# A change to a kernel

A Trainium2 kernel in Tile. Each change is traced through the code before it is run; then its result is given, and at the end why.

## The inputs

From the reference program:

~~~python
D_MODEL = 1024
BATCH = 1
SEQ = 256
DEPTH = 2
MLA_HEADS = 4
MLA_NOPE = 128
MLA_ROPE = 64
MLA_V = 128
MLA_Q_RANK = 384
MLA_KV_RANK = 256
ROPE_THETA = 10000.0
DIFF_HEADS = 4
DIFF_QK = 64
DIFF_V = 2 * DIFF_QK
MIX_WIDTH = MLA_HEADS * MLA_V + DIFF_HEADS * DIFF_V
IN_SIZES = (MLA_Q_RANK, MLA_KV_RANK, MLA_ROPE,
            DIFF_HEADS * 2 * DIFF_QK, DIFF_HEADS * 2 * DIFF_QK, DIFF_HEADS * DIFF_V)
IN_COLS = MLA_Q_RANK + MLA_KV_RANK + MLA_ROPE + 3 * DIFF_HEADS * 2 * DIFF_QK
NUM_BUCKETS = 32
MAX_DISTANCE = 128
D_FF_DENSE = 2816
N_EXPERTS = 8
TOP_K = 2
D_FF_EXPERT = 3584
N_DENSE = (DEPTH + 1) // 2
N_MOE = DEPTH // 2
DN_ALPHA = (2 * DEPTH) ** 0.25
DN_BETA = (8 * DEPTH) ** -0.25
BLOCK_Q = 128
kernel_name = "hybrid_mla_diffattn_deepnorm_moe"
_drawn_inputs = setup_inputs
def setup_inputs(seed: int = 0) -> dict:
    key = jax.random.key(seed)
    ks = jax.random.split(key, 24)
    def nrm(k, shape, scale):
        return jax.random.normal(k, shape, jnp.float32) * scale
    col_scale = jnp.concatenate([jnp.ones((IN_COLS - DIFF_HEADS * DIFF_V,), jnp.float32),
                                 jnp.full((DIFF_HEADS * DIFF_V,), DN_BETA, jnp.float32)])
    return {
        "x": nrm(ks[0], (BATCH, SEQ, D_MODEL), 1.0),
        "rel_bias": nrm(ks[1], (NUM_BUCKETS, DIFF_HEADS), 0.5),
        "w_in": nrm(ks[2], (DEPTH, D_MODEL, IN_COLS), D_MODEL ** -0.5) * col_scale,
        "mla_q_norm": 1.0 + nrm(ks[3], (DEPTH, MLA_Q_RANK), 0.02),
        "mla_kv_norm": 1.0 + nrm(ks[4], (DEPTH, MLA_KV_RANK), 0.02),
        "mla_w_uq": nrm(ks[5], (DEPTH, MLA_Q_RANK, MLA_HEADS * (MLA_NOPE + MLA_ROPE)), MLA_Q_RANK ** -0.5),
        "mla_w_uk": nrm(ks[6], (DEPTH, MLA_KV_RANK, MLA_HEADS * MLA_NOPE), MLA_KV_RANK ** -0.5),
        "mla_w_uv": nrm(ks[7], (DEPTH, MLA_KV_RANK, MLA_HEADS * MLA_V), MLA_KV_RANK ** -0.5 * DN_BETA),
        "diff_lambda": nrm(ks[8], (DEPTH, 4, DIFF_QK), 0.1),
        "diff_norm": 1.0 + nrm(ks[9], (DEPTH, DIFF_V), 0.02),
        "w_o": nrm(ks[10], (DEPTH, MIX_WIDTH, D_MODEL), MIX_WIDTH ** -0.5 * DN_BETA),
        "ln1_g": 1.0 + nrm(ks[11], (DEPTH, D_MODEL), 0.02),
        "ln1_b": nrm(ks[12], (DEPTH, D_MODEL), 0.02),
        "ln2_g": 1.0 + nrm(ks[13], (DEPTH, D_MODEL), 0.02),
        "ln2_b": nrm(ks[14], (DEPTH, D_MODEL), 0.02),
        "ffn_w_gate": nrm(ks[15], (N_DENSE, D_MODEL, D_FF_DENSE), D_MODEL ** -0.5 * DN_BETA),
        "ffn_w_up": nrm(ks[16], (N_DENSE, D_MODEL, D_FF_DENSE), D_MODEL ** -0.5 * DN_BETA),
        "ffn_w_down": nrm(ks[17], (N_DENSE, D_FF_DENSE, D_MODEL), D_FF_DENSE ** -0.5 * DN_BETA),
        "moe_router": nrm(ks[18], (N_MOE, D_MODEL, N_EXPERTS), D_MODEL ** -0.5),
        "moe_w_gate": nrm(ks[19], (N_MOE, N_EXPERTS, D_MODEL, D_FF_EXPERT), D_MODEL ** -0.5 * DN_BETA),
        "moe_w_up": nrm(ks[20], (N_MOE, N_EXPERTS, D_MODEL, D_FF_EXPERT), D_MODEL ** -0.5 * DN_BETA),
        "moe_w_down": nrm(ks[21], (N_MOE, N_EXPERTS, D_FF_EXPERT, D_MODEL), D_FF_EXPERT ** -0.5 * DN_BETA),
    }
def setup_inputs(seed=0):
    import zlib
    import numpy as np
    out = dict(_drawn_inputs(seed))
    spreads = {}
    factors = {'mla_q_norm': 8.0, 'mla_kv_norm': 8.0, 'diff_lambda': 4.604, 'diff_norm': 8.0}
    for name, (base, spread) in spreads.items():
        noise = np.random.default_rng([zlib.crc32(name.encode()), seed]).standard_normal(out[name].shape)
        drawn = base * np.exp(spread * noise) if base else spread * noise
        out[name] = __import__('jax').numpy.asarray(drawn.astype(out[name].dtype))
    for name, factor in factors.items():
        out[name] = (out[name] * factor).astype(out[name].dtype)
    return out
~~~

## The kernel

This version passes the check below. Parts that the changes do not touch are left out, as marked.

~~~python
import math
from contextlib import ExitStack, nullcontext
import numpy as np
import concourse.bass as bass
import concourse.bacc as bacc
import concourse.tile as tile
from concourse import mybir
from concourse.bass_utils import run_bass_kernel_spmd
from concourse.masks import make_identity
F32 = mybir.dt.float32
F32R = mybir.dt.float32r
BF16 = mybir.dt.bfloat16
I32 = mybir.dt.int32
AF = mybir.ActivationFunctionType
ALU = mybir.AluOpType
AX = mybir.AxisListType
PSUM = bass.MemoryType.PSUM
DRAM = bass.MemoryType.DRAM
P = 128
S = 256
D = 1024
KD = D // P
DEPTH = 2
HEADS = 4
NOPE, ROPE = 128, 64
QR, KVR = 384, 256
FF = 2816
E = 8
FE = 3584
RAW, RAW2 = 4, 2
ORDER = [3, 0, 1, 4, 5, 6, 7, 2]
BOUNDS = [32, 64, 96, 128, 160]
NBUCKET = 32
MAXDIST = 128
ALPHA = (2 * DEPTH) ** 0.25
NEG = -1.0e30
C_KV, C_KR, C_DQ, C_DK, C_DV = 384, 640, 704, 1216, 1728
_INS = ['x', 'rel_bias', 'w_in', 'mla_q_norm', 'mla_kv_norm', 'mla_w_uq', 'mla_w_uk', 'mla_w_uv',
# ... lines 39 to 57 left out
def bcast(ap, n=P):
    return bass.AP(tensor=ap.tensor, offset=ap.offset, ap=[[0, n]] + [list(d) for d in ap.ap])
class Route:
    def __init__(self, nc, a, pool, n_experts):
        self.nc, self.pool, self.n = nc, pool, n_experts
        gp, dve = nc.gpsimd, nc.vector
        self.rt = pool.tile([P, KD, E], F32, name="rt")
        self.rt_dram = a['moe_router'][0].rearrange("(k p) e -> p k e", p=P)
        self.iota = pool.tile([P, S], BF16, name="iota")
        gp.iota(self.iota, pattern=[[1, S]], base=0, channel_multiplier=0, allow_small_or_imprecise_dtypes=True)
        self.oh = pool.tile([P, 2, P], F32, name="oh")
    def fetch(self):
        self.nc.gpsimd.dma_start(self.rt, self.rt_dram)
    def logits(self, ps_pool, xT, ident, tmp):
        nc, gp, self.tmp = self.nc, self.nc.gpsimd, tmp
        dve, act, pe = nc.vector, nc.scalar, nc.tensor
        self.tri = tmp.tile([P, 2, P], BF16, name="tri")
# ... lines 75 to 77 left out
        self.low = tmp.tile([P, E, E], F32, name="low")
# ... lines 79 to 81 left out
        rh = tmp.tile([P, KD, E], F32R, name="rth")
        rl = tmp.tile([P, KD, E], F32R, name="rtl")
        act.activation(rh, self.rt, AF.Copy)
        dve.tensor_sub(rl, self.rt, rh.bitcast(F32))
        ps = ps_pool.tile([P, 512], F32, name="tr")
# ... lines 87 to 91 left out
        lt = tmp.tile([E, S], F32, name="lt")
        dve.tensor_copy(lt, ps[:E, :S])
        tp = ps_pool.tile([P, 512], F32, name="tr")
        for t in range(2):
            pe.transpose(tp[:, t * E:(t + 1) * E], lt[:, t * P:(t + 1) * P], ident[:E, :E])
        self.lg = tmp.tile([P, 2, E], F32, name="lg")
        dve.tensor_copy(self.lg.rearrange("p t e -> p (t e)"), tp[:, :2 * E])
    def choose(self):
        pool, dve, lg = self.pool, self.nc.vector, self.lg
        cmp = self.tmp.tile([P, 2, E, E], F32, name="cmp")
        eq = self.tmp.tile([P, 2, E, E], F32, name="eq")
        rank = self.tmp.tile([P, 2, E], F32, name="rank")
        self.maskf = pool.tile([P, 2, E], F32, name="maskf")
        self.maskb = pool.tile([P, 2, E], BF16, name="maskb")
# ... lines 106 to 116 left out
    def places(self, ps_pool):
        nc, pool, tri, maskb, lg = self.nc, self.pool, self.tri, self.maskb, self.lg
        dve, act, pe = nc.vector, nc.scalar, nc.tensor
        ps = ps_pool.tile([P, 512], F32, name="tr")
# ... lines 121 to 125 left out
        self.pos = pool.tile([P, 2, E], F32, name="pos")
        dve.tensor_copy(self.pos.rearrange("p t e -> p (t e)"), ps[:, :2 * E])
        kf = self.tmp.tile([P, E], F32, name="kf")
        self.kind = pool.tile([P, E], I32, name="kind")
# ... lines 130 to 134 left out
        nv = self.tmp.tile([P, 4], F32, name="nv")
        self.gate = gate = pool.tile([P, 2, E], F32, name="gate")
# ... lines 137 to 144 left out
    def kinds(self):
        return [self.nc.values_load(self.kind[0:1, e:e + 1], min_val=0, max_val=len(BOUNDS)) for e in range(self.n)]
def body(ctx, nc, tc, a, out, n_experts=E):
    sync, act, dve, pool, pe = nc.sync, nc.scalar, nc.vector, nc.gpsimd, nc.tensor
    const = ctx.enter_context(tc.tile_pool(name="const", bufs=1))
    raw = ctx.enter_context(tc.tile_pool(name="raw", bufs=RAW))
    dram = ctx.enter_context(tc.tile_pool(name="dram", bufs=1, space=DRAM))
    ident = const.tile([P, P], F32, name="ident")
    make_identity(nc, ident)
    neghalf = const.tile([P, 8], F32, name="neghalf")
    pool.memset(neghalf, -0.5)
    x_sb = const.tile([P, 2, D], F32, name="x_sb")
    def load(ap, src):
        sync.dma_start(ap, src)
        return ap
    def piece(src, parts=1):
        k, n = src.shape[1], src.shape[2]
        t = raw.tile([P, 4096], F32, name="piece")
        v = t[:, :k * n].rearrange("p (a b) -> p a b", b=n)
        for i in range(parts):
            ks = slice(i * k // parts, (i + 1) * k // parts)
            load(v[:, ks], src[:, ks])
        return v
    def rows(ap):
        return ap.rearrange("(k p) f -> p k f", p=P)
    ps_acc = ctx.enter_context(tc.tile_pool(name="ps_acc", bufs=4, space=PSUM))
    ps_mm = ctx.enter_context(tc.tile_pool(name="ps_mm", bufs=2, space=PSUM))
    ps_tr = ctx.enter_context(tc.tile_pool(name="ps_tr", bufs=2, space=PSUM))
    hd = const.tile([P, 2, 512], F32, name="hd")
    route = Route(nc, a, const, n_experts)
    attn = ExitStack()
    units = attn.enter_context(tc.tile_pool(name="units", bufs=1))
    pre = attn.enter_context(tc.tile_pool(name="pre", bufs=1))
    edge = ctx.enter_context(tc.tile_pool(name="edge", bufs=1, side="right"))
    with tc.tile_pool(name="split", bufs=4, side="right") as sp, \
            tc.tile_pool(name="work", bufs=1, side="right") as wk:
        for t in range(2):
            load(x_sb[:, t], a['x'][0, t * P:(t + 1) * P])
        rope = pre.tile([P, 2, 2, 32], F32, name="rope")
        buck = pre.tile([NBUCKET + 1, 2 * S], F32, name="cT0")
        relb = pre.tile([NBUCKET + 1, HEADS], F32, name="relb")
        lamp = pre.tile([P, DEPTH, 4, 64], F32, name="aT1")
        gq = pre.tile([P, DEPTH, 3], F32, name="gq")
        gkv = pre.tile([P, DEPTH, 2], F32, name="gkv")
        gd = pre.tile([P, DEPTH], F32, name="gd")
        bias = pre.tile([P, HEADS, S], F32, name="bias")
        mask = pre.tile([P, S], F32, name="mask")
        neglam = pre.tile([P, DEPTH], F32, name="neglam")
# ... lines 193 to 196 left out
        def small_operands():
            sync.dma_start(relb[:NBUCKET], a['rel_bias'])
            sync.dma_start(buck, a['c_bucket'])
            sync.dma_start(lamp, bcast(a['diff_lambda']))
            sync.dma_start(rope, a['c_rope'].rearrange("(t p) c d -> p t c d", p=P))
            with nc.allow_non_contiguous_dma(reason="a few hundred norm weights"):
                sync.dma_start(gq, a['mla_q_norm'].rearrange("l (k p) -> p l k", p=P))
                sync.dma_start(gkv, a['mla_kv_norm'].rearrange("l (k p) -> p l k", p=P))
                sync.dma_start(gd, a['diff_norm'].rearrange("l p -> p l"))
        def bias_tables():
            tabp = ps_tr.tile([P, 512], F32, name="tr")
            pe.matmul(tabp[:HEADS], relb, buck, start=True, stop=True)
            tab = pre.tile([HEADS, 2 * S], F32, name="cT1")
            dve.tensor_copy(tab, tabp[:HEADS])
            tabd = dram.tile([HEADS, 2 * S], F32, name="tabd")
            pool.dma_start(tabd, tab)
            shifted = pre.tile([P, HEADS, S], F32, name="aT0")
            pool.dma_start(shifted, bass.AP(tensor=tabd.tensor, offset=tabd.offset,
                                            ap=[[1, P], [2 * S, HEADS], [1, S]]))
            return shifted
        def bias_flipped(shifted):
            flip = pre.tile([P, P], F32, name="do")
# ... lines 219 to 221 left out
            for hp in range(2):
                fl = ps_tr.tile([P, 512], F32, name="tr")
# ... lines 224 to 226 left out
            lam = wk.tile([P, DEPTH, 2], F32, name="ss")
            lprod = pre.tile([P, DEPTH * 2, 64], F32, name="ropet")
# ... lines 229 to 238 left out
        def split_into(h, lo, src, after=None):
            hi = act.activation(h, src, AF.Copy)
            with tc.issue_after(after.ins) if after else nullcontext():
                return hi, dve.tensor_sub(lo, src, h.bitcast(F32))
        def split(src, after=None):
            k, n = src.shape[1], src.shape[2]
            h = sp.tile([P, 1024], F32R, name="wh")
            lo = sp.tile([P, 1024], F32R, name="wl")
            hv = h[:, :k * n].rearrange("p (a b) -> p a b", b=n)
            lv = lo[:, :k * n].rearrange("p (a b) -> p a b", b=n)
            split_into(hv, lv, src, after or (norm[-1] if norm else None))
            return hv, lv
        def edge_halves():
            e = edge.tile([P, 2048], F32, name="half")
            return e[:, :D], e[:, D:]
        def early_split(src, parts):
            pair = [p_.rearrange("p (a b) -> p a b", b=src.shape[2]).bitcast(F32R) for p_ in parts]
            split_into(*pair, src)
            return pair
        UNITS = ["qT", "kT", "v", "L0", "L1a", "L1b", "cq", "rk"]
        def unit(name):
            return units.tile([P, 1024], F32, name=name)
        def split_units(srcs):
            out_ = []
            for i, src in enumerate(srcs):
                pair = [unit(UNITS[2 * i + j])[:, :].rearrange("p (a b) -> p a b", b=src.shape[2]).bitcast(F32R)
                        for j in range(2)]
                split_into(*pair, src)
                out_.append(tuple(pair))
            return out_
        def mm3(ps, lt, rt, start, stop):
            pe.matmul(ps, lt[1], rt[0], start=start, stop=False)
            pe.matmul(ps, lt[0], rt[0], start=False, stop=False)
            pe.matmul(ps, lt[0], rt[1], start=False, stop=stop)
        def products(parts):
            for ps, lt, rt, start, stop in parts:
                pe.matmul(ps, lt[0], rt[0], start=start, stop=False)
                pe.matmul(ps, lt[0], rt[1], start=False, stop=False)
            for ps, lt, rt, start, stop in parts:
                pe.matmul(ps, lt[1], rt[0], start=False, stop=stop)
        def at(pair, *idx):
            return tuple(p[idx] for p in pair)
        ALL = slice(None)
        TS = [slice(t * P, (t + 1) * P) for t in range(2)]
        xT = [wk.tile([P, 2, KD, P], F32R, name=n) for n in ("xTh", "xTl")]
        mT = xT
        def to_xT(t, ps_pool=ps_tr, tag="tr"):
            for q in range(2):
                tp = ps_pool.tile([P, 512], F32, name=tag)
                for j in range(4):
                    k = 4 * q + j
                    pe.transpose(tp[:, j * P:(j + 1) * P], x_sb[:, t, k * P:(k + 1) * P], ident)
                last = split_into(*at(xT, ALL, t, slice(4 * q, 4 * q + 4)), tp.rearrange("p (k n) -> p k n", k=4))
            return last
        def power(dst, src, n):
            pool.tensor_tensor(dst, src, neghalf[:, :n], ALU.pow)
        def gain_bias(g, b, l):
            gt, bt = edge_halves()
            pool.dma_start(gt, bcast(a[g][l]))
            pool.dma_start(bt, bcast(a[b][l]))
            return gt, bt
        def layer_norm(t, gb, src):
            st = wk.tile([P, 2, 6], F32, name="st", bufs=2)
# ... lines 302 to 305 left out
            mv = wk.tile([P, 2], F32, name="mv", bufs=2)
            rs = wk.tile([P, 1], F32, name="rs", bufs=2)
# ... lines 308 to 316 left out
        def proj_T(pc, n, evac):
            for m in range(n):
                w = split(pc[:, :, m * P:(m + 1) * P])
                ps = ps_mm.tile([P, 512], F32, name="mm")
                for k in range(KD):
                    mm3(ps[:, :S], at(w, ALL, k), at(xT, ALL, ALL, k), k == 0, k == KD - 1)
                evac(m, ps[:, :S])
        def proj(pc, lT, kt, evac):
            ks, n = pc.shape[1], pc.shape[2]
            pss = [ps_acc.tile([P, 512], F32, name="acc") for _ in range(2)]
            for k0 in range(0, ks, 2):
                kn = min(2, ks - k0)
                w = split(pc[:, k0:k0 + kn])
                for k in range(k0, k0 + kn):
                    for t in range(2):
                        mm3(pss[t][:, :n], at(lT, ALL, t, kt + k), at(w, ALL, k - k0), k == 0, k == ks - 1)
            for t in range(2):
                evac(t, pss[t][:, :n])
        def bank(i):
            return ps_acc.tile([P, 512], F32, name="acc") if i // 2 % 2 else ps_mm.tile([P, 512], F32, name="mm")
        def copy_to(dst):
            return lambda i, ps: act.activation(dst[:, i], ps, AF.Copy)
        def out_proj(pss, lT, w, wk0, k, t, first, last):
            for hf in range(2):
                mm3(pss[t][hf], at(lT, ALL, t, k), at(w, ALL, wk0, slice(hf * 512, (hf + 1) * 512)), first, last)
        def mixer(l, begin):
# ... lines 343 to 348 left out
            pukv = raw.tile([P, 4096], F32, name="piece")
# ... lines 350 to 356 left out
            dv = pre.tile([P, 2, 512], F32, name="dv")
            slabs = [pdv[:, k:k + 2] for k in range(0, KD, 2)]
            ps = [ps_mm.tile([P, 512], F32, name="mm") for _ in range(2)]
            def values(t, k):
                return ps[t], at(xT, ALL, t, k), at(wdv[k // 2], ALL, k % 2), k == 0, k == KD - 1
# ... lines 362 to 378 left out
            cT = [pre.tile([P, 2, 5, P], F32, name=f"cT{j}").bitcast(F32R) for j in range(2)]
            cq = unit("cq")[:, :2 * QR].rearrange("p (t n) -> p t n", t=2)
            ck = pre.tile([P, 2, KVR], F32, name="ck")
            ss = wk.tile([P, 4], F32, name="ss")
# ... lines 383 to 385 left out
            def rotate(dst, src, t, n):
                c = rope[:, t, 0].unsqueeze(1).to_broadcast([P, n, 32])
                s = rope[:, t, 1].unsqueeze(1).to_broadcast([P, n, 32])
                tmp = pre.tile([P, 4, 2, 32], F32, name="ropet")
                sv = src.rearrange("p n (two d) -> p n two d", two=2)
                dv_ = dst.rearrange("p n (two d) -> p n two d", two=2)
                for hf in range(2):
                    dve.tensor_mul(dv_[:, :, hf], sv[:, :, hf], c)
                    dve.tensor_mul(tmp[:, :n, hf], sv[:, :, 1 - hf], s)
                dve.tensor_sub(dv_[:, :, 0], dv_[:, :, 0], tmp[:, :n, 0])
                dve.tensor_add(dv_[:, :, 1], dv_[:, :, 1], tmp[:, :n, 1])
            raw_c = [None] * 4
            def square_sum(i0, dst, n):
                def f(t, ps):
                    raw_c[i0 + t] = ps
                    act.activation(dst[:, t, :n], ps[:, :n], AF.Square, accum_out=ss[:, i0 + t:i0 + t + 1])
                return f
# ... lines 403 to 405 left out
            wuv = early_split(puv, [pre.tile([P, 1024], F32, name=f"aT{j}") for j in range(2)])
# ... lines 407 to 412 left out
            krr = pre.tile([P, 2, 2, 64], F32, name="qr")
            for t in range(2):
                dve.tensor_scalar(cq[:, t], raw_c[t], ss[:, t:t + 1], None, op0=ALU.mult)
                dve.tensor_scalar(ck[:, t, :KVR], raw_c[2 + t][:, :KVR], ss[:, 2 + t:3 + t], None, op0=ALU.mult)
                for j0, n, src, g in ((0, 3, cq, gq), (3, 2, ck, gkv)):
                    tp = ps_tr.tile([P, 512], F32, name="tr")
# ... lines 419 to 427 left out
                tp = ps_tr.tile([P, 512], F32, name="tr")
# ... lines 429 to 433 left out
            def transposed(src, dst, i):
                for kt in range(i + 1):
                    tp = ps_tr.tile([P, 512], F32, name="tr")
                    for h in range(HEADS):
                        pe.transpose(tp[:, h * P:(h + 1) * P], src[:, h, kt * P:(kt + 1) * P], ident)
                    act.activation(dst[kt][:, :, TS[i]], tp.rearrange("p (h n) -> p h n", h=HEADS), AF.Copy)
            def softmax(L):
                nm = wk.tile([P, 4], F32, name="nm", bufs=4)
                sm = wk.tile([P, 4], F32, name="sm", bufs=4)
                dve.tensor_reduce(nm, L, axis=AX.X, op=ALU.max, negate=True)
                for h in range(HEADS):
                    act.activation(L[:, h], L[:, h], AF.Exp, bias=nm[:, h:h + 1], accum_out=sm[:, h:h + 1])
                dve.reciprocal(sm, sm)
                return sm
            def query(h):
                w = split(puq[:, :, h * 192:h * 192 + P])
                ps = bank(h)
                for k in range(3):
                    mm3(ps[:, :S], at(w, ALL, k), at(cT, ALL, ALL, k), k == 0, k == 2)
                act.activation(qnT[:, h], ps[:, :S], AF.Copy)
            diff_L = []
            for i in range(2):
                kn = (i + 1) * P
                off = (1 - i) * P
                if i == 0:
                    L0 = unit("L0").rearrange("p (c h n) -> p c h n", c=2, h=HEADS)
                    L = [L0[:, c] for c in range(2)]
                else:
                    L = [unit(n).rearrange("p (h n) -> p h n", h=HEADS) for n in ("L1a", "L1b")]
# ... lines 463 to 493 left out
            wr = [sp.tile([P, 1024], F32R, name=n)[:, :768].rearrange("p (k h d) -> p k h d", k=3, h=HEADS)
# ... lines 495 to 498 left out
            for t in range(2):
                ps = ps_acc.tile([P, 512], F32, name="acc")
# ... lines 501 to 503 left out
                qr = pre.tile([P, HEADS, 64], F32, name="qr")
                rotate(qr, ps[:, :S].rearrange("p (h d) -> p h d", h=HEADS), t, HEADS)
                tp = ps_tr.tile([P, 512], F32, name="tr")
# ... lines 507 to 516 left out
            for t in range(2):
                ps = ps_acc.tile([P, 512], F32, name="acc")
                for k in range(2):
                    mm3(ps, at(cT, ALL, t, 3 + k), at(wuv, ALL, k), k == 0, k == 1)
                act.activation(v[:, t], ps, AF.Copy)
            aT = [pre.tile([P, HEADS, S], F32, name=f"aT{kt}") for kt in range(2)]
            for i in range(2):
                transposed(diff_L[i][0], aT, i)
                ps = ps_acc.tile([P, 512], F32, name="acc")
                for h in range(HEADS):
                    hs = slice(h * P, (h + 1) * P)
                    for kt in range(i + 1):
                        pe.matmul(ps[:, hs], aT[kt][:, h, TS[i]], dv[:, kt, hs], start=kt == 0, stop=kt == i)
                o = pre.tile([P, HEADS, P], F32, name="do")
                pv = ps.rearrange("p (h d) -> p h d", h=HEADS)
                sq = wk.tile([P, 4], F32, name="sq", bufs=2)
# ... lines 533 to 540 left out
                tp = ps_tr.tile([P, 512], F32, name="tr")
# ... lines 542 to 548 left out
            for i in range(2):
                kn = (i + 1) * P
                off = (1 - i) * P
                L = diff_L[i][1]
                pss = [ps_mm.tile([P, 512], F32, name="mm") for _ in range(2)]
                for hp in range(2):
                    os = [pss[hh][:, hp * S:hp * S + kn] for hh in range(2)]
                    for hh in range(2):
                        h = 2 * hp + hh
                        pe.matmul(os[hh], qnT[:, h, TS[i]], knT[:, h, :kn], start=True, stop=False)
                    for hh in range(2):
                        rs = slice(hh * 64, (hh + 1) * 64)
                        pe.matmul(os[hh], qrT[rs, hp, TS[i]], krT[rs, :kn], start=False, stop=True)
                for hh in range(2):
                    dve.scalar_tensor_tensor(
                        L.rearrange("p (hp hh) n -> p hh hp n", hh=2)[:, hh],
                        pss[hh].rearrange("p (h n) -> p h n", h=2)[:, :, :kn],
                        (NOPE + ROPE) ** -0.5, mask[:, off:off + kn].unsqueeze(1).to_broadcast([P, 2, kn]),
                        op0=ALU.mult, op1=ALU.add)
                sm = softmax(L)
                for h in range(HEADS):
                    dve.tensor_scalar(L[:, h], L[:, h], sm[:, h:h + 1], None, op0=ALU.mult)
                mla_L.append(L)
            gb = gain_bias('ln1_g', 'ln1_b', l)
            pss = [[ps_acc.tile([P, 512], F32, name="acc") for _ in range(2)] for _ in range(2)]
            def latent_values(i):
                ps = ps_mm.tile([P, 512], F32, name="mm")
                for h in range(HEADS):
                    hs = slice(h * P, (h + 1) * P)
                    for kt in range(i + 1):
                        pe.matmul(ps[:, hs], v[:, kt, hs], aT[kt][:, h, TS[i]], start=kt == 0, stop=kt == i)
                split_into(*at(mT, ALL, i, slice(0, 4)), ps.rearrange("p (h n) -> p h n", h=HEADS))
            for k in range(4):
                w = split(pwo[1][:, k:k + 1], first_scaled)
                for t in range(2):
                    out_proj(pss, mT, w, 0, 4 + k, t, k == 0, False)
                if k < 2:
                    transposed(mla_L[k], aT, k)
# ... lines 587 to 589 left out
            for t in range(2):
                for k in range(4):
                    out_proj(pss, mT, w[k], 0, k, t, False, k == 3)
            def finish(t):
                norm.append(layer_norm(t, gb, pss[t]))
                to_xT(t)
            return finish
        def dense_ffn(l, begin):
            gb = gain_bias('ln2_g', 'ln2_b', l)
            wg, wu, wd = rows(a['ffn_w_gate'][0]), rows(a['ffn_w_up'][0]), rows(a['ffn_w_down'][0])
            nf = FF // P
            chunks = [(0, 2)] + [(c0, 4) for c0 in range(2, nf, 4)]
            pss = None
            for c0, cn in chunks:
                cs = slice(c0 * P, (c0 + cn) * P)
                pc = [piece(w[:, :, cs]) for w in (wg, wu)]
                pd = piece(wd[:, c0:c0 + cn])
                hT = [pre.tile([P, 2, 4, P], F32, name=f"aT{j}").bitcast(F32R) for j in range(2)]
                if c0 == 0:
                    w = split_units([p_[:, k:k + 4] for p_ in pc for k in (0, 4)])
                    pst = [[p_.tile([P, 512], F32, name=n) for _ in range(2)] for p_, n in ((ps_mm, "mm"), (ps_acc, "acc"))]
                    for t in range(2):
                        begin(t)
                        ps = pst[t]
                        products([(ps[m][:, :S], at(xT, ALL, t, k), at(w[2 * m + k // 4], ALL, k % 4),
                                   k == 0, k == KD - 1) for m in range(2) for k in range(KD)])
                    for t in range(2):
                        ps = pst[t]
                        sg = wk.tile([P, S], F32, name="sg", bufs=2)
                        act.activation(sg, ps[0][:, :S], AF.Silu)
                        dve.tensor_mul(sg, sg, ps[1][:, :S])
                        tp = ps_tr.tile([P, 512], F32, name="tr")
                        for j in range(2):
                            pe.transpose(tp[:, j * P:(j + 1) * P], sg[:, j * P:(j + 1) * P], ident)
                        split_into(*at(hT, ALL, t, slice(0, 2)), tp[:, :S].rearrange("p (j n) -> p j n", j=2))
                    pss = [[ps_acc.tile([P, 512], F32, name="acc") for _ in range(2)] for _ in range(2)]
                else:
                    for j in range(cn):
                        ps = ps_mm.tile([P, 512], F32, name="mm")
                        for m in range(2):
                            w = split(pc[m][:, :, j * P:(j + 1) * P])
                            for k in range(KD):
                                mm3(ps[:, m * S:(m + 1) * S], at(w, ALL, k), at(xT, ALL, ALL, k), k == 0, k == KD - 1)
                        sg = wk.tile([P, S], F32, name="sg", bufs=2)
                        act.activation(sg, ps[:, :S], AF.Silu)
                        dve.tensor_mul(sg, sg, ps[:, S:])
                        split_into(*at(hT, ALL, ALL, j), sg.rearrange("p (t n) -> p t n", t=2))
                if c0 + cn < nf:
                    for j in range(cn):
                        w = split(pd[:, j:j + 1])
                        for t in range(2):
                            out_proj(pss, hT, w, 0, j, t, c0 + j == 0, False)
                else:
                    w = [split(pd[:, j:j + 1]) for j in range(cn)]
                    for t in range(2):
                        for j in range(cn):
                            out_proj(pss, hT, w[j], 0, j, t, False, j == cn - 1)
            def finish(t):
                norm.append(layer_norm(t, gb, pss[t]))
                to_xT(t)
            return finish
# ... lines 651 to 655 left out
        raw2 = ctx.enter_context(tc.tile_pool(name="raw2", bufs=RAW2))
        gate = ExitStack()
        units = gate.enter_context(tc.tile_pool(name="gate", bufs=1))
        tmp = gate.enter_context(tc.tile_pool(name="route", bufs=1))
        w0 = []
        for n in ('moe_w_gate', 'moe_w_up'):
            w0.append(piece(rows(a[n][0, ORDER[0]])[:, :, :512], 2))
        w0[0] = split_units([w0[0][:, k:k + 2] for k in range(0, KD, 2)])
        begin(0)
        w0[1] = [split(w0[1][:, k:k + 2]) for k in range(0, KD, 2)]
        def first_chunk(t, m):
            products([(ps[t][m], at(xT, ALL, t, k), at(w0[m][k // 2], ALL, k % 2), k == 0, k == KD - 1)
                      for k in range(KD)])
        def first_hidden(t):
            act.activation(hd[:, t], ps[t][0], AF.Silu)
            dve.tensor_mul(hd[:, t], hd[:, t], ps[t][1])
        ps = [[p_.tile([P, 512], F32, name=n) for _ in range(2)] for p_, n in ((ps_mm, "mm"), (ps_acc, "acc"))]
# ... lines 673 to 683 left out
        raw3 = ctx.enter_context(tc.tile_pool(name="raw3", bufs=2))
    moe(ctx, nc, tc, a, out, (raw, raw2, raw3, edge), x_sb, hd, route, ident, neghalf, (ps_acc, ps_mm, ps_tr), n_experts)
def moe(ctx, nc, tc, a, out, raws, x_sb, hd, route, ident, neghalf, psums, n_experts):
    sync, act, dve, pool, pe = nc.sync, nc.scalar, nc.vector, nc.gpsimd, nc.tensor
    ps_acc, ps_mm, ps_tr = psums
    sp = ctx.enter_context(tc.tile_pool(name="msplit", bufs=3))
    mc = ctx.enter_context(tc.tile_pool(name="mconst", bufs=1))
    wk = ctx.enter_context(tc.tile_pool(name="mwork", bufs=1))
    def split_into(h, lo, src):
        act.activation(h, src, AF.Copy)
        dve.tensor_sub(lo, src, h.bitcast(F32))
    acc = mc.tile([P, 2, D], F32, name="acc")
    iota, pos, gate = route.iota, route.pos, route.gate
    HS = [slice(0, 512), slice(512, D)]
    def bank(kind):
        p_, n = {"mm": (ps_mm, "mm"), "acc": (ps_acc, "acc"), "tr": (ps_tr, "tr")}[kind]
        return p_.tile([P, 512], F32, name=n)
    def widths(i):
        return [512, 1024, 1024, 1024] if i == 0 else [1024, 1024, 1024, 512]
    flow = []
    for i in range(n_experts):
        ws = widths(i)
        for c in range(len(ws) + 1):
            for m in range(3):
                cc = c if m < 2 else c - 1
                if 0 <= cc < len(ws) and not (i == 0 and cc == 0 and m < 2):
                    flow += [(i, cc, m, h) for h in range(ws[cc] // 256)]
    place = {u: q for q, u in enumerate(flow)}
    raw, raw2, raw3, edge = raws
    pieces = [pool_.tile([P, 4096], F32, name="piece") for pool_ in (raw, raw, raw2, raw2, raw, raw, raw3, raw3)]
    halves = [p_[:, n * 2048:(n + 1) * 2048] for p_ in pieces for n in range(2)] + [edge.tile([P, 2048], F32, name="half")]
    def view(u):
        i, c, m, h = u
        return halves[place[u] % len(halves)].rearrange("p (a b) -> p a b", b=widths(i)[c] if m < 2 else D)
    def fetch(q):
        if q >= len(flow):
            return
        i, c, m, h = u = flow[q]
        w = a[('moe_w_gate', 'moe_w_up', 'moe_w_down')[m]][0, ORDER[i]].rearrange("(k p) n -> p k n", p=P)
        width, off = widths(i)[c], sum(widths(i)[:c])
        v = view(u)
        k = v.shape[1]
        if m < 2:
            sync.dma_start(v, w[:, h * k:(h + 1) * k, off:off + width])
        elif width == 1024:
            w = a['moe_w_down'][0, ORDER[i]].rearrange("(b p j) n -> p b j n", p=P, j=2)
            sync.dma_start(v, w[:, off // 256 + h])
        else:
            k0 = off // P + h * k
            for p in range(2 if q + 1 == len(flow) else 1):
                n = k // 2 if q + 1 == len(flow) else k
                sync.dma_start(v[:, p * n:(p + 1) * n], w[:, k0 + p * n:k0 + (p + 1) * n])
    def done(u):
        fetch(place[u] + len(halves))
    latest = {}
    def picked(src, oh, j0, kind="tr"):
        tp = bank(kind)
        for j in range(4):
            for t in range(2):
                ins = pe.matmul(tp[:, j * P:(j + 1) * P], src[:, t, (j0 + j) * P:(j0 + j + 1) * P], oh[:, t],
                                  start=t == 0, stop=t == 1)
        latest["pick"] = ins
        return tp
    def four(tp):
        return tp.rearrange("p (k n) -> p k n", k=4)
    def onehot(dst, e, off, weight, n=P):
        for t in range(2):
            dve.tensor_scalar(dst[:, t].rearrange("p (g n) -> p g n", n=n),
                              iota[:, off:off + n].unsqueeze(1).to_broadcast([P, P // n, n]),
                              pos[:, t, e:e + 1], weight[:, t, e:e + 1], op0=ALU.is_equal, op1=ALU.mult)
    def shares(sc, e, off, n=P):
        onehot(oh, e, off, gate, n)
        places_of(sc)
    def places_of(sc):
        tp = bank("tr")
        for t in range(2):
            ins = pe.transpose(tp[:, t * P:(t + 1) * P], oh[:, t], ident)
        latest["sc"] = act.activation(sc, tp[:, :S], AF.Copy)
        return ins
    h_all = hd.rearrange("p a b -> p (a b)")
    def whole(tag, n=1024, pool_=wk):
        return pool_.tile([P, n], F32, name=tag)
    def part(tag, pool_=wk):
        return pool_.tile([P, 1024], F32R, name=tag)
    oh = route.oh
    backs = [mc.tile([P, S], F32, name=f"sc{n}") for n in range(2)]
    def scatter(sc, n, total, last=False):
        for t in range(2):
            for hf in range(2):
                pe.matmul(total[t][hf], sc[:n, t * P:(t + 1) * P], hd[:n, hf], start=False, stop=last)
    def bring(sc, e):
        pss = [[bank(k) for _ in range(2)] for k in ("tr", "acc")]
        for t in range(2):
            for hf in range(2):
                pe.matmul(pss[t][hf], sc[:, t * P:(t + 1) * P], hd[:, hf], start=True, stop=True)
        for t in range(2):
            for hf in range(2):
                o = acc[:, t, HS[hf]]
                dve.scalar_tensor_tensor(o, pss[t][hf], gate[:, t, e:e + 1], o, op0=ALU.mult, op1=ALU.add)
    def split(src):
        h, lo = part("wh", sp), part("wl", sp)
        n = src.shape[-1]
        split_into(h[:, :n], lo[:, :n], src)
        return h, lo
    def mm3(ps, lt, rt, start, stop):
        pe.matmul(ps, lt[1], rt[0], start=start, stop=False)
        pe.matmul(ps, lt[0], rt[0], start=False, stop=False)
        return pe.matmul(ps, lt[0], rt[1], start=False, stop=stop)
    class Part:
        def __init__(self, x, hT0, n, off, parts, kinds, sums):
            self.n, self.off, self.parts, self.kinds = n, off, parts, kinds
            self.g = P // n
            self.y = [bank("acc") for _ in range(sums)]
            self.blocks, self.hT0 = 0, hT0
            if parts:
                self.x, self.h, self.hT = None, h_all, [part("hT"), part("hTl")]
                if hT0 is not None:
                    split_into(*[t[:, :512] for t in self.hT], hT0)
            elif not off:
                self.x, self.h, self.hT = x, h_all, [whole("hT")]
            elif off < P:
                self.x, self.h, self.hT = x, whole("h2", 256), [whole("hT2", 256)]
            else:
                if n == P:
                    self.x, self.h, self.hT = whole("wh", pool_=sp), whole("wl", pool_=sp), [whole("wh", pool_=sp)]
                else:
                    self.x, self.h, self.hT = whole("x2", 256), whole("h2", 256), [whole("hT2", 256)]
        def tokens(self, k):
            if self.parts:
                return [t[:, k * P:(k + 1) * P] for t in self.x]
            if self.off == P:
                c0 = k * P if self.n == P else k % 2 * P + k // 2 * self.n
                return self.x[:, c0:c0 + self.n]
            return self.x[:, k * P + self.off:k * P + self.off + self.n]
        def products(self, m, v, k0):
            w = v.shape[2] // self.g
# ... lines 820 to 822 left out
            for k in range(k0, k0 + v.shape[1]):
                at = dict(start=k == 0, stop=k == KD - 1)
                if self.parts and k < 4 and self.x is None:
                    for j, ps in enumerate(self.ps):
                        pe.matmul(ps, xg[:, k * P:(k + 1) * P], v[:, k - k0, j * 512:(j + 1) * 512], **at)
                    continue
                if self.parts:
                    if self.x is None:
                        self.x = [part("xgh"), part("xgl")]
# ... lines 832 to 834 left out
                    for j, ps in enumerate(self.ps):
                        mm3(ps, self.tokens(k), [x[:, j * 512:(j + 1) * 512] for x in s], **at)
                    continue
                for j, ps in enumerate(self.ps):
                    for g in range(self.g):
                        pe.matmul(ps[g * self.n:(g + 1) * self.n, :b], self.tokens(k),
                                  v[:, k - k0, g * w + j * b:g * w + (j + 1) * b], **at)
        def active(self, m, width):
            w = width // self.g
            for j, ps in enumerate(self.ps):
                b = min(w, 512)
                h = self.h[:, j * 512:j * 512 + b]
                if m == 0:
                    act.activation(h, ps[:, :b], AF.Silu)
                else:
                    dve.tensor_mul(h, h, ps[:, :b])
        def into_hT(self, j0, tp):
            n = tp.shape[-1]
            if self.parts:
                split_into(*[x[:, j0:j0 + n] for x in self.hT], tp)
            else:
                act.activation(self.hT[0][:, j0:j0 + n], tp, AF.Copy)
        def turned(self, width):
            self.blocks = width // self.g // P
            for j0 in range(0, self.blocks, 4):
                tp, nb = bank("tr"), min(4, self.blocks - j0)
                for j in range(j0, j0 + nb):
                    b = j // 2 * 256 + j % 2
                    cols = slice(b, b + 255, 2) if width == 1024 else slice(j * P, (j + 1) * P)
                    pe.transpose(tp[:, (j - j0) * P:(j - j0 + 1) * P], self.h[:, cols], ident)
                self.into_hT(j0 * P, tp[:, :nb * P])
        def hidden(self, j):
            if self.blocks:
                c0 = j % self.blocks * P + j // self.blocks * self.n
            elif self.off == P:
                c0 = j * self.n
            elif not self.parts:
                return self.hT0[:, j * P + self.off:j * P + self.off + self.n]
            else:
                c0 = j * P
            x = [t[:, c0:c0 + self.n] for t in self.hT]
            return x if self.parts else x[0]
        def down(self, v, j0, first, last, cut=512):
            w = min(D // self.g, 512)
            for j in range(2):
                at = dict(start=first and j0 + j == 0, stop=last and j == 1)
                if self.parts:
                    s = split(v[:, j])
                    for hf in range(2):
                        latest["down"] = mm3(self.y[hf], self.hidden(j0 + j), [x[:, HS[hf]] for x in s], **at)
                    continue
                for i in range(D // w):
                    y, g, c = self.result(i)
                    for q in range(0, w, cut):
                        b = min(w, cut)
                        latest["down"] = pe.matmul(y[g * self.n:(g + 1) * self.n, c + q:c + q + b], self.hidden(j0 + j),
                                                   v[:, j, i * w + q:i * w + q + b], **at)
        def result(self, i):
            g = i % self.g
            return (self.y[i], 0, 0) if self.n == P else (self.y[g % len(self.y)], g, 0)
        def end(self):
            r0 = self.off % P
            to = hd.rearrange("p a b -> p (a b)")
            w = min(D // self.g, 512)
            for i in range(D // w):
                y, g, c = self.result(i)
                x = act if (i + bool(r0)) % 2 else dve
                copy = act.copy if x is act else dve.tensor_copy
                ins = copy(to[r0:r0 + self.n, i * w:(i + 1) * w], y[g * self.n:(g + 1) * self.n, c:c + w])
                if x is dve:
                    latest["end"] = ins
    A, ACC, TR = "mm", "acc", "tr"
    CLASSES = [[(32, 0, False, (A, A), 2)],
               [(64, 0, False, (A, A), 2)],
               [(64, 0, False, (A, A), 1), (32, 64, False, (ACC, ACC), 1)],
               [(P, 0, True, (A, ACC), 2)],
               [(P, 0, True, (A, A), 2), (32, P, False, (ACC, ACC), 1)],
               [(P, 0, True, (A, A), 2), (P, P, False, (TR, TR), 2)]]
    def pick(q, kind="tr"):
        (act.copy if q else dve.tensor_copy)(xg[:, q * 512:(q + 1) * 512], picked(x_sb, oh, 4 * q, kind))
    def pick_few(src, w, tmp, to):
        n = 32
        tp = bank("tr")
        for t in range(2):
            for g in range(4):
                pe.matmul(tp[g * n:(g + 1) * n, :w], oh[:, t, :n], src[:, t, g * w:(g + 1) * w],
                          start=t == 0, stop=t == 1)
        act.copy(tmp[:, :w], tp[:, :w])
        tp = bank("tr")
        for c in range(0, w, P):
            pe.transpose(tp[:, c:c + P], tmp[:, c:c + P], ident)
        act.copy(to, tp[:, :w])
    def scatter_few(sc, y):
        n = 32
        pss = [bank(k) for k in ("mm", "mm", "tr", "tr")]
        for t in range(2):
            for g, ps in enumerate(pss):
                gs = slice(g * n, (g + 1) * n)
                pe.matmul(ps[:, t * S:(t + 1) * S], sc[gs, t * P:(t + 1) * P], y[gs], start=True, stop=True)
        for g, ps in enumerate(pss):
            o = acc[:, :, g * S:(g + 1) * S]
            dve.tensor_add(o, o, ps.rearrange("p (t n) -> p t n", t=2))
    def bring_weighted(sc, n):
        for t in range(2):
            for hf in range(2):
                ps, o = bank("tr"), acc[:, t, HS[hf]]
                pe.matmul(ps, sc[:n, t * P:(t + 1) * P], hd[:n, hf], start=True, stop=True)
                dve.tensor_add(o, o, ps)
    def expert(i, cls, hT0, mine, sc2):
        e, ws = ORDER[i], widths(i)
        final = i + 1 == n_experts
        parts = [Part(xg, hT0, *p_) for p_ in CLASSES[cls]]
        beyond = [p_ for p_ in parts if p_.off == P]
        few = bool(beyond) and beyond[0].n < P
        def pick_beyond(p_):
            onehot(oh, e, P, route.maskf)
            if few:
                pick_few(x_sb, 256, p_.h, p_.x)
                if i == 0:
                    pick_few(hd, P, p_.h, p_.hT[0][:, :P])
                return
            for src, j0, to in ((x_sb, 0, p_.x[:, :512]), (x_sb, 4, p_.x[:, 512:]), (hd, 0, p_.hT[0][:, :512])):
                if src is x_sb or i == 0:
                    act.activation(to, picked(src, oh, j0), AF.Copy)
        to_pick = beyond[:]
        at_once = cls == 5
        step, turn = len(parts), parts[:]
        def by_turns(units, f):
            for u0 in range(0, len(units), step):
                for p_ in turn:
                    if p_ in to_pick:
                        to_pick.remove(p_)
                        pick_beyond(p_)
                    for u in units[u0:u0 + step]:
                        f(p_, u)
                turn.reverse()
                for u in units[u0:u0 + step]:
                    done(u)
        def down(c):
            n = ws[c] // 256
            cut = 256 if cls == 1 and c == 1 else 512
            by_turns([(i, c, 2, h) for h in range(n)], lambda p_, u: p_.down(
                view(u), 2 * u[3], c == 0, c + 1 == len(ws) and u[3] + 1 == n, cut))
        for c, width in enumerate(ws):
            if i == 0 and c == 0:
                continue
            for m in range(2):
                by_turns([(i, c, m, h) for h in range(width // 256)], lambda p_, u: p_.products(
                    m, view(u), u[3] * (KD * 256 // width)))
                if m == 0 and c > (i == 0) and not at_once:
                    for p_ in parts:
                        p_.turned(ws[c - 1])
                for p_ in turn[::-1]:
                    p_.active(m, width)
            if c:
                down(c - 1)
            if at_once and c + 1 < len(ws):
                for p_ in parts:
                    p_.turned(width)
        for p_ in parts:
            p_.turned(ws[-1])
        if i == 0:
            for t in range(2):
                act.activation(acc[:, t], x_sb[:, t], AF.Copy, scale=ALPHA)
        if beyond:
            shares(sc2, e, P, beyond[0].n)
        if not final:
            onehot(oh, ORDER[i + 1], 0, route.maskf)
        total = None
        if final:
            shares(mine, e, 0)
            total = [[bank(k) for hf in range(2)] for k in ("mm", "tr" if beyond else "acc")]
            for t in range(2):
                for hf in range(2):
                    pe.matmul(total[t][hf], ident, acc[:, t, HS[hf]], start=True, stop=False)
            free = halves[place[i, 2, 2, 0] % len(halves)]
            gb = [free[:, m * D:(m + 1) * D] for m in range(2)]
            for v, n in zip(gb, ('ln2_g', 'ln2_b')):
                sync.dma_start(v, bcast(a[n][1]))
        turn[:] = parts[::-1]
        down(len(ws) - 1)
        for p_ in beyond:
            if few and not final:
                act.copy(p_.h, p_.y[0][:, :S])
                scatter_few(sc2, p_.h)
            else:
                p_.end()
                if final:
                    scatter(sc2, p_.n, total)
                else:
                    bring_weighted(sc2, p_.n)
        used = sum(p_.n for p_ in parts if p_.off < P)
        for r0, r1 in ((32, 64), (64, P), (96, P)):
            if r0 >= used and not (r0 == 96 and used <= 64):
                pool.memset(hd[r0:r1], 0.0)
        for p_ in parts:
            if p_.off < P:
                p_.end()
        if final:
            scatter(mine, P, total, True)
            last_norm(total, gb)
            return
        with tc.issue_after(latest["down"].ins):
            turned = places_of(sc2)
        ahead(i + 1, (pe, turned), (act, latest["sc"]), (dve, latest["end"]))
    def last_norm(z, gb):
        o = out.rearrange("o (t p) d -> p (o t) d", p=P)
        sums = wk.tile([P, 8], F32, name="sums")
        for t in range(2):
            mv = wk.tile([P, 2], F32, name=f"mv{t}")
            rs = wk.tile([P, 1], F32, name=f"rs{t}")
            if t == 0:
                st = wk.tile([P, 2, 6], F32, name="st")
                for hf in range(2):
                    dve.bn_stats(st[:, hf], z[t][hf])
                dve.bn_aggr(mv, st)
                dve.tensor_scalar(mv[:, 1:2], mv[:, 1:2], 1e-5, None, op0=ALU.add)
            else:
                for hf in range(2):
                    act.activation(hd[:, hf], z[t][hf], AF.Copy, scale=-1.0 / (32 * D), accum_out=sums[:, hf:hf + 1])
                act.activation(sums[:, 2:3], sums[:, 0:1], AF.Identity, bias=sums[:, 1:2])
                act.activation(mv[:, 0:1], sums[:, 2:3], AF.Copy, scale=-32.0)
                for hf in range(2):
                    act.activation(hd[:, hf], z[t][hf], AF.Square, scale=1.0 / 32, bias=sums[:, 2:3],
                                   accum_out=sums[:, 4 + hf:5 + hf])
                pool.tensor_tensor(mv[:, 1:2], sums[:, 4:5], sums[:, 5:6], ALU.add)
                pool.tensor_scalar(mv[:, 1:2], mv[:, 1:2], 1e-5, None, op0=ALU.add)
            pool.tensor_tensor(rs, mv[:, 1:2], neghalf[:, :1], ALU.pow)
            for hf in range(2):
                v = acc[:, t, HS[hf]]
                dve.scalar_tensor_tensor(v, z[t][hf], mv[:, 0:1], gb[0][:, HS[hf]], op0=ALU.subtract, op1=ALU.mult)
                dve.scalar_tensor_tensor(v, v, rs, gb[1][:, HS[hf]], op0=ALU.mult, op1=ALU.add)
                sync.dma_start(o[:, t, HS[hf]], v)
    for q in range(len(halves)):
        fetch(q)
    kinds = route.kinds()
    xg = mc.tile([P, 1024], F32, name="xg")
    def ahead(i, *behind):
        for x, ins in behind:
            with tc.issue_after(ins.ins):
                tc.switch_hint({x.engine: kinds[ORDER[i]]}, len(CLASSES), f"expert{i}")
    for i, e in enumerate(ORDER):
        hT0 = None
# ... lines 1078 to 1084 left out
        else:
            for q in range(2):
                pick(q, "mm")
            bring(backs[(i - 1) % 2], ORDER[i - 1])
        for cls in tc.Switch(kinds[e], len(CLASSES), f"expert{i}"):
            expert(i, cls, hT0, backs[i % 2], backs[(i + 1) % 2])
def kernel(**inputs):
    nc = bacc.Bacc("TRN2", target_bir_lowering=False, num_devices=1)
    arrays, aps = {}, {}
    given = {name: np.ascontiguousarray(inputs[name]) for name in _INS}
    for name, v in {**given, **constants()}.items():
        arrays[f"in_{name}_dram"] = v
        aps[name] = nc.dram_tensor(f"in_{name}_dram", v.shape, mybir.dt.from_np(v.dtype), kind="ExternalInput").ap()
    out = nc.dram_tensor("out_0_dram", (1, S, D), F32, kind="ExternalOutput").ap()
    with tile.TileContext(nc) as tc, ExitStack() as ctx:
        body(ctx, nc, tc, aps, out)
    r = run_bass_kernel_spmd(nc, [arrays], core_ids=[0])
    return r.results[0]["out_0_dram"]
~~~

## The check

Each version is built for the chip and then run in the instruction-level simulator with its race detector on. The run must end, and the outputs must be finite and agree with the reference within bounds. A version can fail by a data race, a semaphore race, a deadlock, NaN or inf, wrong values, a read of memory that it has not written, or a refusal by the build. The simulator fills memory that was never written with NaN and refuses most reads of bytes that still belong to an earlier tile. Tile gives a tile its slot at its first write; tiles of one tag take their slots in the order in which the code first writes them, while other ready work may be reordered; a deadlock over slots is found when the kernel is built.

## Change 1, to the kernel above

~~~diff
--- before.py
+++ after.py
@@ -880,8 +880,9 @@
                 at = dict(start=first and j0 + j == 0, stop=last and j == 1)
                 if self.parts:
                     s = split(v[:, j])
-                    for hf in range(2):
-                        latest["down"] = mm3(self.y[hf], self.hidden(j0 + j), [x[:, HS[hf]] for x in s], **at)
+                    for q in range(0, D, cut):
+                        latest["down"] = mm3(self.y[q // 512][:, q % 512:q % 512 + cut], self.hidden(j0 + j),
+                                             [x[:, q:q + cut] for x in s], **at)
                     continue
                 for i in range(D // w):
                     y, g, c = self.result(i)
@@ -944,6 +945,9 @@
         e, ws = ORDER[i], widths(i)
         final = i + 1 == n_experts
         parts = [Part(xg, hT0, *p_) for p_ in CLASSES[cls]]
+        grouped = final and parts[0].n == 32
+        if grouped:
+            parts[0].y = parts[0].y[:1]
         beyond = [p_ for p_ in parts if p_.off == P]
         few = bool(beyond) and beyond[0].n < P
         def pick_beyond(p_):
@@ -972,9 +976,9 @@
                     done(u)
         def down(c):
             n = ws[c] // 256
-            cut = 256 if cls == 1 and c == 1 else 512
+            cut = 256 if c == 1 and cls in ((1, 3, 5) if i else (1, 4)) else 512
             by_turns([(i, c, 2, h) for h in range(n)], lambda p_, u: p_.down(
-                view(u), 2 * u[3], c == 0, c + 1 == len(ws) and u[3] + 1 == n, cut))
+                view(u), 2 * u[3], c == 0, c + 1 == len(ws) and u[3] + 1 == n, 512 if p_.off else cut))
         for c, width in enumerate(ws):
             if i == 0 and c == 0:
                 continue
@@ -1002,7 +1006,7 @@
             onehot(oh, ORDER[i + 1], 0, route.maskf)
         total = None
         if final:
-            shares(mine, e, 0)
+            shares(mine, e, 0, 32 if grouped else P)
             total = [[bank(k) for hf in range(2)] for k in ("mm", "tr" if beyond else "acc")]
             for t in range(2):
                 for hf in range(2):
@@ -1023,6 +1027,24 @@
                     scatter(sc2, p_.n, total)
                 else:
                     bring_weighted(sc2, p_.n)
+        if grouped:
+            y = whole("h2", 256)
+            dve.tensor_copy(y[:, :P], parts[0].y[0][:, :P])
+            act.copy(y[:, P:], parts[0].y[0][:, P:S])
+            first = {}
+            for r in range(2):
+                for t in range(2):
+                    for hf in range(2):
+                        g = 2 * hf + (r + t) % 2
+                        gs = slice(g * 32, (g + 1) * 32)
+                        ins = pe.matmul(total[t][hf][:, g % 2 * S:(g % 2 + 1) * S], mine[gs, t * P:(t + 1) * P], y[gs],
+                                        start=False, stop=r == 1)
+                        if r:
+                            tc.add_manual_dep(ins.ins, first[t, hf].ins.name, mybir.DependencyInfo(
+                                mybir.DependencyClass.Sync, mybir.DependencyReason.DATA), reason="groups of rows")
+                        first[t, hf] = ins
+            last_norm(total, gb)
+            return
         used = sum(p_.n for p_ in parts if p_.off < P)
         for r0, r1 in ((32, 64), (64, P), (96, P)):
             if r0 >= used and not (r0 == 96 and used <= 64):
~~~

### Trace

1. The hunks, in order.
 - H1, `Part.down`, `parts` branch: the loop over `hf` becomes a loop over `q` in steps of `cut`. It touches the PSUM tiles `self.y` (tag "acc"), `s` (tags "wh", "wl") and the `start`/`stop` flags.
 - H2, `expert`: adds `grouped`; for the final expert in class 0, `y` is cut from two "acc" tiles to one.
 - H3, `down(c)`: `cut` is 256 at `c == 1` for classes 1, 3, 5 (i > 0) or 1, 4 (i == 0). Parts with `off` keep 512.
 - H4: `shares(mine, e, 0, 32)` when grouped; touches `oh`, a "tr" bank, `mine`.
 - H5: new ending for `grouped`: SBUF tile "h2", two PSUM reads of `y[0]`, eight row-tile matmuls into `total`, four manual dependencies.

2. H1 with `cut == 512`: q = 0, 512 gives `y[0][:, 0:512]`, `y[1][:, 0:512]` and `x[:, 0:512]`, `x[:, 512:1024]`. These are the old `HS` slices.

3. H1 with `cut == 256`: q = 0, 256, 512, 768 write `y[0][:, 0:256]`, `y[0][:, 256:512]`, `y[1][:, 0:256]`, `y[1][:, 256:512]`, each from the matching columns of `s`. All lie within a bank and within the 1024 columns of `s`. Can a second `start` in one bank clear the first group's written-bits? The Trainium skill, "PSUM — Partial Sum Buffer", says that a starting matmul clears the bits over the whole bank on the quadrants it writes. Here `start=first and j0 + j == 0` with `first = c == 0`, while 256 needs `c == 1`. `stop` needs `c + 1 == len(ws)`, so c = 3. Every cut matmul has both flags false and adds onto columns that chunk 0 wrote 512 wide.

4. H3: which parts see 256? Classes 3, 4, 5 begin with `(P, 0, True, ...)`, `off` 0, two `y` tiles, so `q // 512` is 0 or 1. The second part of class 4 is `(32, P, ...)` and that of class 5 is `(P, P, ...)`; both take 512 through `512 if p_.off else cut`. Class 1 keeps 256 at c = 1 for every i. At i = 0, `down(1)` is called at loop c = 2, after `down(0)` at c = 1 has started the group. The float32r matmul with 256 moving columns is a width `dense_ffn` prints too (`ps[m][:, :S]`), and it is under the 512 limit.

5. H2: class 0 is `(32, 0, False, (A, A), 2)`, `g = 4`, `w = 256`. `result(i)` now gives `(y[i % 1], i, 0)`, so output columns `i*256:(i+1)*256` land in `y[0][32i:32i+32, 0:256]`. The four starts at c = 0 fall in four quadrants of one bank, which that page calls independent. All 128 partitions, columns 0:256, are written. Only class 0 has `parts[0].n == 32`, and it has no `beyond`.

6. H2 leaves the second `bank("acc")` tile with no writer and no reader. Since a tile gets its slot at its first write, it never holds one. How the builder treats the release of an untouched tile is not shown by the printed lines, and the Trainium skill does not say. This remains a residual risk for the build.

7. Slots of "acc" (`bufs=4`) when grouped. Before: two `y` plus `total[1]` (two) makes 4. After: one `y` plus two makes 3. `total[0]` takes both "mm" slots once the last `active` has read `self.ps`; the final `down` uses only `y`. The lines that allocate `self.ps` are left out; `kinds` is `(A, A)`, the "mm" tag. "tr" is used briefly by `turned` and `places_of`. No cycle forms.

8. H4: `onehot` with `n=32` writes `oh[p, t, g*32 + j] = (j == pos) * gate` for g = 0..3, as `iota[:, 0:32]` is broadcast to `[P, 4, 32]`. `places_of` transposes, so `mine[g*32 + j, t*P + p]` holds the gate-weighted one-hot, repeated in each quadrant, on all 128 partitions and 256 columns. With `BOUNDS[0] = 32` the places fit. The lines for `gate` and `pos` are partly left out; the use of `gate` as weight is unchanged by the diff.

9. H5, the tile: `whole("h2", 256)` is `[128, 256]` fp32 in `wk`, `bufs=1`. Class 0's part has `off` 0 and takes `h_all`, so no other "h2" is live in this branch. The tag already has this size in classes 2 and 4, so no space is added. Columns 0:128 are written by `dve.tensor_copy` and 128:256 by `act.copy`, before any matmul reads `y[gs]`.

10. The two copies read one PSUM bank from VectorE and ScalarE on all quadrants. Reads against reads collide, by the PSUM page. Both operands are slices of the single tile `parts[0].y[0]`, and Tile's bank tracking serialises two engines on one bank within a tensor. Both also wait on the last `down` matmul as readers of that tile. Neither engine is GpSimd; each has one PSUM input.

11. H5, the matmuls, `g = 2*hf + (r + t) % 2`.
 - r = 0: (t0, hf0) g0; (t0, hf1) g2; (t1, hf0) g1; (t1, hf1) g3.
 - r = 1: (t0, hf0) g1; (t0, hf1) g3; (t1, hf0) g0; (t1, hf1) g2.
 Each `total[t][hf]` gets both column halves once. Group g writes columns `g % 2 * 256` onward of half `hf`, global column `hf*512 + g%2*256 = g*256`, which matches step 5. Both operands start at partition 32g with K = 32, M = 128, N = 256, so the row position agrees; the output starts at partition 0.

12. Do two row tiles write one bank at once? The Trainium skill, "PSUM — Partial Sum Buffer", warns that different row tiles may not share a bank concurrently and that software must order them. Within one r the four matmuls go to four different tiles, hence four banks. Across r each bank is written by two row tiles, for example g0 then g1 in `total[0][0]`. The line `tc.add_manual_dep(ins.ins, first[t, hf].ins.name, ... DependencyClass.Sync ...)` puts a synchronised edge on exactly that pair, all four times; `first[t, hf]` is read before it is reassigned. The r = 0 matmuls follow the full-array `ident` seeds, with the whole final `down` and the copies of step 10 between them as data dependencies.

13. Accumulation: the seeds `pe.matmul(total[t][hf], ident, acc[...], start=True, stop=False)` set the bits on all columns of each bank. No later start hits those banks, as `y[0]` is another tile. The eight matmuls add. Each bank's last matmul (r = 1) carries `stop`; the r = 0 columns receive none of their own, which has no effect on the values. Rows j above the token count come from zero one-hot columns, are finite, and meet zero weights in `mine`.

14. The early `return` skips the `hd` memsets, `end` and `scatter`. `last_norm` only writes `hd` as scratch and reads `total`, `gb`, `sums`; Tile orders that write after the `turned` reads of `h_all`. `latest[...]` is unused on the final path.

15. Weighing. No fault was found that is certain. The cut is confined to flagless matmuls, and the grouped layout maps columns correctly. The riskiest new access is the r = 1 row-tile write into a bank already written by another row tile, closed by the `Sync` `add_manual_dep`. The branch also runs only if expert 2 draws at most 32 tokens, against a mean of 64, though it is always built. The open risks are a build refusal over the untouched tile, and the split stop flags. The forecast is a pass.

Verdict before the run: it passes the check (chance of passing: 80 in 100).

### Result

The version failed with a data race.

~~~text
PsumBankConflict: PSUM bank conflict (core 0): PE WRITE(mm_41933) and the earlier PE WRITE(mm_41933) both use PSUM bank 4, partitions 0-31, and nothing orders them: the earlier instruction is PE instruction #6705 and engine PE is only synchronized with PE instructions through #6704. PSUM collision: two Tensor Engine matmuls from different row tiles (stationary operands at SBUF partitions 0 and 32, tiling mode 32x128) write the same PSUM bank quadrant (partitions 0-127 and 0-127) without ordering. The PE array runs different row tiles of one tiling mode concurrently; on trn2 this is NRT error 1004 (PSUM_COLLISION) at 4 or more fp32 columns per matmul and silently wrong sums at 1-2 columns.
Prior Instruction I-41962 :  PE Matmult wait:S[Activation_49]>=1368 out=[dt.float32@mm_41933_set:[[512, 128], [1, 256]]] in=[dt.float32@h2_41959_set:[[256, 32], [1, 256]], dt.float32@sc1_4567_set:[[256, 32], [1, 128]]] start_tensor_calc=False stop_tensor_calc=False tile_size=(32, 128) tile_position=(0, 0)  update:S[PE_49]++1
Current Instruction I-41966 :  PE Matmult out=[dt.float32@mm_41933_set+256:[[512, 128], [1, 256]]] in=[dt.float32@h2_41959_set+8192:[[256, 32], [1, 256]], dt.float32@sc1_4567_set+8192:[[256, 32], [1, 128]]] start_tensor_calc=False stop_tensor_calc=True tile_size=(32, 128) tile_position=(32, 0)  update:S[PE_49]++1
~~~

## Trying a fix

The message names two writes of one "mm" bank. I-41962 is the earlier, PE instruction #6705, row tile (0, 0), columns from 0; I-41966 is the current one, tile (32, 0), columns from 256. They are r = 0 (g = 0) and r = 1 (g = 1) of `total[0][0]`, four matmuls apart. I-41966 prints no wait, and PE is synchronized with itself only through #6704, so `tc.add_manual_dep(...)` with `Sync` produced no semaphore wait between these PE instructions. Step 12 relied on it. All four banks have the pair. A repair must supply a completion wait before r = 1. Copying `y` again between the passes does so through ScalarE and VectorE: the copies overwrite what r = 0 reads and write what r = 1 reads. Row tiles, grouped columns and the `down` cut stay.

~~~diff
--- before.py
+++ after.py
@@ -1030,18 +1030,13 @@
         if grouped:
             y = whole("h2", 256)
-            dve.tensor_copy(y[:, :P], parts[0].y[0][:, :P])
-            act.copy(y[:, P:], parts[0].y[0][:, P:S])
-            first = {}
             for r in range(2):
+                dve.tensor_copy(y[:, :P], parts[0].y[0][:, :P])
+                act.copy(y[:, P:], parts[0].y[0][:, P:S])
                 for t in range(2):
                     for hf in range(2):
                         g = 2 * hf + (r + t) % 2
                         gs = slice(g * 32, (g + 1) * 32)
-                        ins = pe.matmul(total[t][hf][:, g % 2 * S:(g % 2 + 1) * S], mine[gs, t * P:(t + 1) * P], y[gs],
-                                        start=False, stop=r == 1)
-                        if r:
-                            tc.add_manual_dep(ins.ins, first[t, hf].ins.name, mybir.DependencyInfo(
-                                mybir.DependencyClass.Sync, mybir.DependencyReason.DATA), reason="groups of rows")
-                        first[t, hf] = ins
+                        pe.matmul(total[t][hf][:, g % 2 * S:(g % 2 + 1) * S], mine[gs, t * P:(t + 1) * P], y[gs],
+                                  start=False, stop=r == 1)
             last_norm(total, gb)
             return
~~~

Each second-pass copy spans all 128 partitions of `y`, so it waits for all four r = 0 matmuls; each r = 1 matmul reads both copied halves and waits for both engines. That orders all four bank pairs through semaphores. The values are the same, `y` stays one tile, and `parts[0].y[0]` still leaves three of four "acc" slots used. What remains is a later fault that this one hid, such as the r = 0 columns without their own `stop`. A pass is likely. Chance of passing: 86 in 100.

The patched version passed the check.

The pass confirms that a wait through ScalarE and VectorE orders the two rounds; the patched version was not run on a chip. The patch cures the fault. A completion wait was not the only possible repair, as the try said: a layout that gives each row tile its own bank would also remove the conflict. It gives up the overlap between rounds: the first r = 1 matmul waits for all four r = 0 matmuls, not only for the one in its own bank. The second pair of copies rewrites values that `y` already holds. No other printed place shows the same slip.

## Why change 1 failed

The deciding rule is in the message: the array runs different row tiles of one tiling mode concurrently, so two of them must not write one bank quadrant without ordering. Within one PSUM tile, Tile adds no direct wait to queue order between two TensorE accesses to one PSUM bank.

Before the change, `scatter` called `pe.matmul` with `sc[:n, ...]`, whose rows start at partition 0. No bank of `total` received two different row tiles.

A chip is exposed too: an overlap at 256 columns raises error 1004. Whether these two overlap there was not run.

The trace in hindsight. Step 12 named the right pair and the right rule, then closed it wrongly: the line "puts a synchronised edge on exactly that pair". It took `DependencyClass.Sync` for a completion wait and never asked which engines sit at the two ends. The code shows both `ins` and `first[t, hf]` coming from `pe.matmul`. The kernel avoids the case elsewhere: `scatter_few` gives each `g` its own bank, and the `rs` matmuls write separate `pss[hh]`.

Step 15 repeated the error ("closed by the `Sync` `add_manual_dep`"). It also discounted the branch by a mean of 64 tokens, yet the conflict is reported inside it.

The risks of steps 6 and 15, the untouched "acc" tile and the split stop flags, stand in the patched version, which passed, and were not faults. The index tables of step 11 recount correctly.

To carry over. Where a change makes matmuls of different row tiles write one PSUM bank, check which engines sit at the ends of the ordering edge. A manual edge from matmul to matmul produced no wait here, so look for separate banks, or for a semaphore wait that holds the later matmul until the earlier one is complete; the patch gets that wait through two other engines.
